# A change to a kernel

A Trainium2 kernel in raw Bass. Each change is traced through the code before it is run; then its result is given, and at the end why.

## The inputs

From the reference program:

~~~python
D_MODEL = 1024
BATCH = 1
SEQ = 256
DEPTH = 2
ATTN_HEADS = 16
HEAD_DIM = 64
ATTN_WIDTH = ATTN_HEADS * HEAD_DIM
IDX_HEADS = 8
IDX_DIM = 64
IDX_SCALE = (IDX_HEADS ** -0.5) * (IDX_DIM ** -0.5)
TOPK_MAX = 256
Q_BLOCK = 128
ROPE_THETA = 10000.0
D_INNER = 2 * D_MODEL
SSM_HEAD_DIM = 64
SSM_HEADS = D_INNER // SSM_HEAD_DIM
SSM_GROUPS = 4
HEADS_PER_GROUP = SSM_HEADS // SSM_GROUPS
D_STATE = 128
SSM_CONV = 4
SSM_CHUNK = 256
XBC_WIDTH = D_INNER + 2 * SSM_GROUPS * D_STATE
D_FF = 2816
FFN_CONV = 3
EPS = 1e-6
SPLITS = (ATTN_WIDTH, ATTN_WIDTH, ATTN_WIDTH, IDX_HEADS * IDX_DIM, IDX_DIM, IDX_HEADS,
          D_INNER, XBC_WIDTH, SSM_HEADS, D_MODEL, D_MODEL)
IN_WIDTH = sum(SPLITS)
SPLIT_POINTS = tuple(int(v) for v in np.cumsum(SPLITS)[:-1])
DEPTH_2 = 1
N_HEADS = D_MODEL // HEAD_DIM
N_MOBA = N_HEADS // 4
N_FOX = (N_HEADS - N_MOBA) // 2
N_DIL = N_HEADS - N_MOBA - N_FOX
N_ALIBI = N_MOBA + N_DIL
MOBA_BLOCK = 256
MOBA_TOPK = 3
MOBA_QCHUNK = 32
def setup_inputs(seed=0):
    out = dict(first_inputs(seed))
    for name, value in second_inputs(seed + 1).items():
        if name != "x":
            out[name + "_2"] = value
    return out
def setup_inputs(seed=0):
    import zlib
    import numpy as np
    out = dict(_drawn_inputs(seed))
    spreads = {}
    factors = {'q_norm_g': 7.449,
     'k_norm_g': 7.283,
     'ssm_conv_b': 8.0,
     'd_skip': 3.242,
     'ffn_conv_b': 8.0,
     'attn_norm_2': 2.978,
     'q_gain_2': 6.313,
     'k_gain_2': 6.254,
     'out_gain_2': 4.468,
     'mlp_norm_2': 3.542}
    for name, (base, spread) in spreads.items():
        noise = np.random.default_rng([zlib.crc32(name.encode()), seed]).standard_normal(out[name].shape)
        drawn = base * np.exp(spread * noise) if base else spread * noise
        out[name] = __import__('jax').numpy.asarray(drawn.astype(out[name].dtype))
    for name, factor in factors.items():
        out[name] = (out[name] * factor).astype(out[name].dtype)
    return out
~~~

## The kernel

This version passes the check below. Parts that the changes do not touch are left out, as marked.

~~~python
import math
from contextlib import ExitStack
import numpy as np
import concourse.bass as bass
from concourse import mybir
ds = bass.ds
P = 128
SEQ, D, DEPTH = 256, 1024, 2
TT = SEQ // P
KT = D // P
HEADS, HD = 16, 64
IDX_HEADS = 8
# ... lines 13 to 28 left out
U_IDX, U_XBC, U_Z, U_Q, U_K, U_V = 0, 3, 15, 23, 27, 31
U_GA, U_GM, U_SO, U_AO, U_OUT, U_UP, U_DN = 35, 39, 43, 47, 51, 55, 77
XBC_ORDER = (8, 9, 10, 11, 0, 1, 2, 3, 4, 5, 6, 7)
DN_CHUNKS, DN2_CHUNKS, SO_CHUNKS = 6, 8, 4
NG = U_DN + 4
V_G, V_OUT, V_UP, V_DN = 12, 14, 18, 34
RING = 4
CHUNK = 4 * 256
def parts(u0, u1, n=2):
# ... lines 38 to 47 left out
ADA_FIRST = 2 * KT
ADA_BLOCKS = [(0, 2), (0, 3), (0, 4), (0, 5), (1, 0), (1, 1), (1, 2), (1, 3), (1, 4), (1, 5)]
def chunk_at(l, u, p):
    return l * NCH + POS[l][u, p]
# ... lines 52 to 82 left out
class Banks:
    def __init__(self, new_bank, new_sem, name, per_layer):
        self.bank = [new_bank(f"{name}_bank{b}") for b in range(2)]
# ... lines 86 to 88 left out
    def use(self, l, i):
        b = i % 2
        return b, l * ((self.per_layer + 1 - b) // 2) + i // 2
def build(nc, x_t, c_col, pos, consts, alibi, params, b_ada, params2, rows2, w_ada0, w_ada, stream, out):
# ... lines 93 to 95 left out
    with ctx:
        def sb(name, shape, dt=f32):
            return ctx.enter_context(nc.sbuf_tensor(name, shape, dt))
# ... lines 99 to 101 left out
        w_hi = sb("w_hi", [P, RING, CHUNK], f32r)
        w_lo = sb("w_lo", [P, RING, CHUNK], f32r)
        XT = sb("residual", [P, KT, SEQ])
# ... lines 105 to 112 left out
        gain = sb("gain", [P, KT])
        ident_b = sb("ident_b", [P, P], bf16)
        maskT_b = sb("maskT_b", [P, P], bf16)
        ones = sb("ones", [P, P])
# ... lines 117 to 121 left out
        rs = sb("rstd_row", [P, 2, SEQ])
        probs = sb("probs", [P, 2, CW])
        probsT = sb("probsT", [P, 2, CW])
        keep_bias = sb("keep_bias", [P, CW])
        work = sb("work", [P, 4, 512])
        small = sb("small", [P, 256])
        root = sb("head_root", [P, 3, 32])
# ... lines 129 to 134 stand in the diff
        neg_cs = sb("neg_cs", [P, TT, 32])
        a_row = work[0:32, 2, 0:SEQ]
        cs_row = sb("cs_row", [P, SEQ])
        cs_split = sb("cs_split", [P, SEQ], f32r)
# ... lines 139 to 141 left out
        q_squares = work[:, 2:4, 0:SEQ]
# ... lines 143 to 156 left out
        HH = sb("h_hi", [P, KT, SEQ], f32r)
        HL = sb("h_lo", [P, KT, SEQ], f32r)
        region = overlay(
# ... lines 160 to 170 left out
            [("pad_ada", [P, KT * SEQ], f32), ("ada_first", [P, ADA_FIRST, D], f32)],
            [("pad_o", [P, 56 * SEQ], f32), ("o_tok", [P, TT, D], f32)],
            [("pad_s", [P, 72 * SEQ], f32), ("sq", [P, KT, SEQ], f32)])
        (qkv, iq, iqT, ik, ikT, idx_relu, idx_score, idx_left, xs, bc, zg) = region[0]
        (_, qT, kT), (gates, _, OTH, OTL, YBH, YBL, xdt), (FH, FL), (F2H, F2L) = region[1:5]
        (_, alibi_sb, fox_bias, rows2_sb, g2), (_, ada_first), (_, o_mix), (_, sq) = region[5:]
        ident = cst[:, slice(*CST["ident"])]
        causal = cst[:, slice(*CST["causal"])]
# ... lines 179 to 185 left out
        gemm_read = [sem("gemm_read0"), sem("gemm_read1")]
        S = Banks(bank, sem, "score", 60)
        T = Banks(bank, sem, "turn", 45)
        O = Banks(bank, sem, "outp", 22)
        mod_ps = S.bank[1][:, CW:CW + 2 * KT]
        shift_ps = T.bank[1][:, 0:KT]
# ... lines 192 to 195 left out
        O_N1, O_Y, O_AT, O_N2 = 0, 1, 17, 21
# ... lines 197 to 200 left out
        hi_ready, lo_ready, chunk_done = sem("hi_ready"), sem("lo_ready"), sem("chunk_done")
        ada_full = [sem("ada_full0"), sem("ada_full1")]
        ada_used, ada_summed, c_silu = sem("ada_used"), sem("ada_summed"), sem("c_silu")
        c_full, x_full, shift_ready = sem("c_full"), sem("x_full"), sem("shift_ready")
        first_full = [sem(f"first_full{i}") for i in range(ADA_FIRST // 2)]
        first_used = sem("first_used")
        in_full, prm_full, tab_full, out_full = sem("in_full"), sem("prm_full"), sem("tab_full"), sem("out_full")
        set_up, c_ready, sin_arg, sin_done = sem("set_up"), sem("c_ready"), sem("sin_arg"), sem("sin_done")
        sq_ready, x_root, h_scaled, h_hi_ready, h_ready = (
            sem("sq_ready"), sem("x_root"), sem("h_scaled"), sem("h_hi_ready"), sem("h_ready"))
        idx_rot, relu_done = sem("idx_rot"), sem("relu_done")
        qk_squared, qk_sum, qk_root, q_rot, k_rot = sem("qk_squared"), sem("qk_sum"), sem("qk_root"), sem("q_rot"), sem("k_rot")
# ... lines 213 to 215 left out
        max_ready, exp_done, o_ready, o_full = sem("max_ready"), sem("exp_done"), sem("o_ready"), sem("o_full")
        oT_hi_ready, oT_ready = sem("oT_hi_ready"), sem("oT_ready")
        g_ready, y_done = sem("g_ready"), sem("y_done")
        y_gated, y_sq, y_root, y_scaled, y_hi, y_ready = (
            sem("y_gated"), sem("y_sq"), sem("y_root"), sem("y_scaled"), sem("y_hi"), sem("y_ready"))
# ... lines 221 to 223 left out
        og_in, og_root, sig_done = sem("og_in"), sem("og_root"), sem("sig_done")
# ... lines 225 to 228 left out
        def gemm_use(l, o):
            n = l * NG + o
            return n % 2, n // 2
        def gemm_of(l, o):
            return gemm[gemm_use(l, o)[0]]
        def ada_tile(l, stage, i):
            return 48 * l + {"scan": 0, "attention": 16, "down": 32}[stage] + i
        def ada_column(n):
            l, m = ADA_BLOCKS[n]
            return 48 * l + 8 * m
# ... lines 239 to 251 left out
        def _(sp):
# ... lines 253 to 268 left out
            sp.dma_start(XT[:], x_t.rearrange("(k p) t -> p k t", p=P)).then_inc(x_full, 16)
# ... lines 270 to 283 left out
            for g in range(N_CHUNKS):
# ... lines 285 to 291 left out
                if l < DEPTH and c == NCH - 1:
                    for o in range(U_DN - 2, U_DN):
                        b, k = gemm_use(l, o)
                        sp.wait_ge(gemm_read[b], k + 1)
# ... lines 296 to 298 left out
                if l == DEPTH and c == 7:
                    sp.wait_ge(chunk_done, DEPTH * NCH)
                    sp.wait_ge(h_ready, (2 * DEPTH + 1) * KT)
# ... lines 302 to 304 left out
            for j in range(4):
                b, k = gemm_use(DEPTH, V_DN + j)
                sp.wait_ge(gemm_read[b], k + 1)
                sp.dma_start(o3[:, 2 * j:2 * j + 2, :], XT[:, 2 * j:2 * j + 2, :]).then_inc(out_full, 16)
            sp.wait_ge(out_full, 64)
        @block.gpsimd
        def _(pool):
            for g in range(N_CHUNKS):
# ... lines 313 to 316 left out
                if g >= RING:
                    pool.wait_ge(chunk_done, g - RING + 1)
                nc.gpsimd.tensor_tensor(w_lo[:, s, 0:n], w_raw[:, s, 0:n], w_hi[:, s, 0:n].bitcast(f32),
                                        ALU.subtract).then_inc(lo_ready, 1)
        @block.scalar
        def _(act):
            A = nc.scalar.activation
            def high(g):
# ... lines 325 to 330 left out
                if g >= RING:
                    act.wait_ge(chunk_done, g - RING + 1)
                A(w_hi[:, s, 0:n], w_raw[:, s, 0:n], ACT.Copy).then_inc(hi_ready, 1)
            def ahead(l, chunks):
                for u, p in chunks:
                    high(chunk_at(l, u, p) + RING)
            def unit_done(l, u):
                act.wait_ge(chunk_done, unit_end(l, u))
                return gemm_of(l, u), gemm_read[gemm_use(l, u)[0]]
            def square(j, summed=None):
                if summed:
                    b, k = gemm_use(summed[0], summed[1] + j)
                    act.wait_ge(gemm_read[b], k + 1)
                A(sq[:, 2 * j:2 * j + 2, :], XT[:, 2 * j:2 * j + 2, :], ACT.Square).then_inc(sq_ready, 1)
            def sum_root(l, which):
# ... lines 346 to 352 stand in the diff
                    act.wait_ge(h_scaled, n * KT + kt + 1)
                    if bias is None:
                        A(HH[:, kt, :], sq[:, kt, :], ACT.Copy).then_inc(h_hi_ready, 1)
                    else:
                        A(HH[:, kt, :], sq[:, kt, :], ACT.Identity, bias=bias[:, kt:kt + 1]).then_inc(h_hi_ready, 1)
            def norm(l, which, bias):
                sum_root(l, which)
                h_high(l, which, bias)
            def residual_units(l, u0):
                chunks = crossed(u0) + parts(u0 + 2, u0 + 4)
# ... lines 363 to 377 stand in the diff
                    if squared and 0 < j < 3:
                        square(j - 1, (l, u0))
            def head_exp(l, h):
# ... lines 381 to 385 left out
            def attention(l):
                t0 = T_AT if l < DEPTH else T2_AT
                for p in range(HEADS // 2):
# ... lines 389 to 392 left out
                    if l < DEPTH and p < 7:
                        ahead(l, [(U_SO + p // 2, 2 * (p % 2)), (U_SO + p // 2, 2 * (p % 2) + 1)])
                    turn_evac(l, 2 * p, t0)
                if l < DEPTH:
                    ahead(l, [(U_SO + 3, 2), (U_SO + 3, 3)])
            def y_high(l, hf):
                hi = YBH if hf else HH
                if not hf:
                    act.wait_ge(chunk_done, unit_end(l, U_SO - 1))
# ... lines 402 to 404 left out
            def decayed_exp(l, h):
                b, k = S.use(l, S_SSM + h)
# ... lines 407 to 409 left out
            def turn_round(l, i, dst, r):
                b, k = T.use(l, i)
                act.wait_ge(T.full[b], k + 1)
                A(dst[:, 2 * r:2 * r + 2, :], T.bank[b][:], ACT.Copy).then_inc(T.read[b], 1)
            def turn_evac(l, h, t0):
                b, k = T.use(l, t0 + h)
                act.wait_ge(T.full[b], k + 1)
                A(probsT[:, h % 2, :], T.bank[b][:, 0:CW], ACT.Copy).then_inc(T.read[b], 1)
            def turn_qk(l, t0):
                for r in range(0, 8, 2):
                    b, k = T.use(l, t0 + r)
# ... lines 421 to 424 left out
            def square_y(l, f):
# ... lines 426 to 429 left out
                A(work[:, f % 4, SEQ:2 * SEQ], zg[:, f, :], ACT.Square).then_inc(y_sq, 1)
            def turn_o(l, t0):
                for r in range(4):
                    b, k = T.use(l, t0 + r)
                    act.wait_ge(T.full[b], k + 1)
                    A(OTH[:, 2 * r:2 * r + 2, :], T.bank[b][:], ACT.Copy).then_inc(oT_hi_ready, 1)
            act.wait_ge(c_full, 16)
            A(small[:, 0:KT], c_act[:], ACT.Tanh, scale=0.5).then_inc(c_ready, 1)
# ... lines 438 to 445 left out
            act.wait_ge(shift_ready, 1)
            h_high(0, 0, mod[:, 0, 0:KT])
            for l in range(DEPTH):
# ... lines 449 to 452 left out
                A(small[:, 0:64], small[:, 0:64], ACT.Exp).then_inc(sp_exp, 1)
                A(small[:, 128:160], prm[:, slice(*PRM["alog"])], ACT.Exp).then_inc(sp_exp, 1)
                def conv_silu(i):
                    b, k = gemm_use(l, U_XBC + i)
                    act.wait_ge(gemm_read[b], k + 1)
# ... lines 458 to 460 left out
                for i in range(12):
                    u, v = U_XBC + i, XBC_ORDER[i]
                    ahead(l, parts(u, u + 1))
# ... lines 464 to 472 left out
                    if 2 <= i < 6:
                        for h in range(2 * i - 4, 2 * i - 2):
                            b, k = S.use(l, S_IDX + h)
# ... lines 476 to 478 left out
                for i in range(8):
                    ahead(l, parts(U_Z + i, U_Z + i + 1))
# ... lines 481 to 496 left out
                def late_parts(chunks):
                    for u, p in chunks:
                        ahead(l, [(u, p)])
                        if p:
                            late_unit(u)
                def y_roots(hf):
# ... lines 503 to 509 stand in the diff
                    ahead(l, [scan_part(h)])
                    if h % 2:
                        token_square(U_Q + h // 2)
                        if h > 1:
                            square_y(l, h // 2 - 1)
# ... lines 515 to 521 stand in the diff
                    late_parts([scan_part(h)])
                    if 18 <= h < 22:
                        turn_round(l, T_Q + h - 18, qT, h - 18)
                    if 25 <= h < 29:
# ... lines 526 to 535 left out
                def mix_high(j):
                    act.wait_ge(mix_ready, l * 4 + j + 1)
                    A(HH[:, 2 * j:2 * j + 2, :], gates[:, 0, 2 * j:2 * j + 2, :], ACT.Copy, scale=0.5).then_inc(mix_hi, 1)
                ahead(l, crossed(U_AO) + [(U_AO + 2, 0)])
                mix_high(0)
                mix_high(1)
                ahead(l, [(U_AO + 2, 1), (U_AO + 3, 0)])
                mix_high(2)
                ahead(l, [(U_AO + 3, 1)])
                mix_high(3)
                residual_units(l, U_OUT)
                norm(l, 1, mod[:, l, 24:32])
                def up_gate(i):
                    b, k = gemm_use(l, U_UP + i)
                    act.wait_ge(gemm_read[b], k + 1)
                    if i >= 4:
                        act.wait_ge(up_ready, l * FT + i - 3)
                    A(work[:, i % 4, 0:SEQ], conv[:, i % 2, SEQ:2 * SEQ], ACT.Silu).then_inc(up_silu, 1)
                def up_high(i):
                    act.wait_ge(up_prod, l * FT + i + 1)
                    A(FH[:, i, :], work[:, i % 4, 0:SEQ], ACT.Copy).then_inc(up_hi, 1)
                for u in range(U_UP, U_DN):
                    i = u - U_UP
                    n = l * FT + i
                    ahead(l, crossed(u)[0:3] if i == 0 else crossed(u - 1)[3:] if i == 1 else parts(u, u + 1))
# ... lines 561 to 575 left out
                down_units(l, U_DN, DN_CHUNKS, True)
            l = DEPTH
            norm(l, 0, None)
            for u in range(0, V_G + 2):
                ahead(l, crossed(u)[0:3] if u == 0 else crossed(u - 1)[3:] if u == 1 else parts(u, u + 1))
                unit_done(l, u)
                if u < V_G:
                    i, j = u // 4, u % 4
                    A(qkv[:, i, :, 256 * j:256 * j + 256], gemm[u % 2][:].rearrange("p (t n) -> p t n", t=TT),
                      ACT.Copy).then_inc(gemm_read[u % 2], 1)
                else:
                    a, n = (0, 256) if u == V_G else (256, G_COLS - 256)
                    A(g2[:, :, a:a + n], gemm[u % 2][:].rearrange("p (t n) -> p t n", t=TT)[:, :, 0:n],
                      ACT.Copy).then_inc(gemm_read[u % 2], 1)
# ... lines 590 to 603 stand in the diff
            def up2_high(i):
                b, k = gemm_use(l, V_UP + i)
                act.wait_ge(gemm_read[b], k + 1)
                A(F2H[:, 2 * i:2 * i + 2, :], work[:, i % 4, :], ACT.Copy).then_inc(up_hi, 1)
            for u in range(V_UP, V_DN):
                i = u - V_UP
                ahead(l, crossed(u)[0:3] if i == 0 else crossed(u - 1)[3:] if i == 1 else parts(u, u + 1))
                unit_done(l, u)
                if i >= 2:
                    b, k = gemm_use(l, u - 2)
                    act.wait_ge(gemm_read[b], k + 1)
# ... lines 615 to 617 left out
            up2_high(V_DN - V_UP - 1)
            down_units(l, V_DN, DN2_CHUNKS, False)
        @block.vector
        def _(dve):
            V = nc.vector
            def stt(out, in0, scalar, in1, op0, op1):
                return V.scalar_tensor_tensor(out=out, in0=in0, scalar=scalar, in1=in1, op0=op0, op1=op1)
            def mods(a, n, ps):
                V.tensor_tensor(mod_flat[:, a:a + n], ps, bada[:, a:a + n], ALU.add)
            def ada(i):
                dve.wait_ge(ada_full[i % 2], 16 * (i // 2 + 1))
                acc, k = ada_acc[:, (i // KT) % 2, :], i % KT
                if k == 0:
                    if i >= 2 * KT:
                        dve.wait_ge(ada_summed, i // KT - 1)
                    V.tensor_scalar(acc, ada_w[:, i % 2, :], c_act[:, 0:1], None, ALU.mult).then_inc(ada_used, 1)
                else:
# ... lines 635 to 649 stand in the diff
                n = 2 * l + which
                if scale_col is None:
                    V.tensor_copy(gain[:], g_col)
                else:
                    stt(gain[:], scale_col, 1.0, g_col, ALU.add, ALU.mult)
# ... lines 655 to 681 stand in the diff
                n = TT * heads * 32
                views = [w[:, i, 0:n].rearrange("p (t h e) -> p t h e", t=TT, e=32) for i in range(4)]
                t = [tab[i].unsqueeze(2).to_broadcast([P, TT, heads, 32]) for i in range(4)]
                x = [src[:, :, :, 0:32], src[:, :, :, 32:64]]
                dve.drain()
                for i, half in enumerate((0, 1, 1, 0)):
                    ins = V.tensor_tensor(views[i], x[half], t[i], ALU.mult)
                return ins, views
            def rope_sums(dst, views):
                dve.drain()
                V.tensor_tensor(dst[:, :, :, 0:32], views[0], views[1], ALU.subtract)
# ... lines 693 to 695 left out
            def unit_done(l, u):
                dve.wait_ge(chunk_done, unit_end(l, u))
                return gemm_of(l, u), gemm_read[gemm_use(l, u)[0]]
            def qk_norm(l, i, g_row):
                r = small[:, 64 + 32 * i:96 + 32 * i]
                for tt in range(TT):
                    x = qkv[:, i, tt, :]
                    for hf in range(2):
                        dve.drain()
                        V.tensor_tensor(work[:, hf, :], x[:, 512 * hf:512 * hf + 512], x[:, 512 * hf:512 * hf + 512], ALU.mult)
                        dve.drain()
                        V.tensor_reduce(out=r[:, 16 * tt + 8 * hf:16 * tt + 8 * hf + 8],
                                        in_=work[:, hf, :].rearrange("p (h e) -> p h e", e=HD), axis=AX.X, op=ALU.add)
                dve.drain()
                V.tensor_scalar(r, r, 1.0 / HD, EPS, ALU.mult, ALU.add).then_inc(qk_sum, 1)
                dve.wait_ge(qk_root, DEPTH + i + 1)
                r, v = root[:, i, :], r
                rsqrt(r, v, work[:, 0, 0:32])
# ... lines 714 to 723 left out
            def softplus(x, u, n, sign):
                z, z2, s = small[:, 160:160 + n], work[:, 3, 0:n], work[:, 3, 64:64 + n]
# ... lines 726 to 753 left out
            def attention(l, bias_of, between):
# ... lines 755 to 759 left out
                def normalise(q4):
                    b, k = O.use(l, o0 + q4)
                    dve.wait_ge(o_full, 6 * l + 2 + q4)
# ... lines 763 to 769 left out
                    ins.then_inc(O.read[b], 1)
# ... lines 771 to 797 left out
            def turn_o(l, t0):
                for r in range(4):
                    b, k = T.use(l, t0 + r)
                    dve.wait_ge(oT_hi_ready, l * 4 + r + 1)
                    V.tensor_tensor(OTL[:, 2 * r:2 * r + 2, :], T.bank[b][:].rearrange("p (k t) -> p k t", k=2),
                                    OTH[:, 2 * r:2 * r + 2, :].bitcast(f32), ALU.subtract).then_inc(T.read[b], 1)
            def mix_down(l, j):
                dve.wait_ge(mix_hi, l * 4 + j + 1)
                stt(HL[:, 2 * j:2 * j + 2, :], gates[:, 0, 2 * j:2 * j + 2, :], 0.5,
                    HH[:, 2 * j:2 * j + 2, :].bitcast(f32), ALU.mult, ALU.subtract).then_inc(mix_low, 1)
            def add_to_x(l, o, j, g_col):
# ... lines 809 to 812 left out
                ins.then_inc(gemm_read[b], 1)
# ... lines 814 to 818 left out
            V.tensor_scalar(c_act[:], small[:, 0:KT], 0.5, None, ALU.mult).then_inc(c_silu, 1)
# ... lines 820 to 850 left out
            dve.wait_ge(first_used, KT)
            mods(KT, KT, mod_ps[:, KT:2 * KT])
            for l in range(DEPTH):
# ... lines 854 to 872 left out
                stt(small[:, 0:64], d2, -1.0, d2, ALU.mult, ALU.min).then_inc(sp_in, 1)
# ... lines 874 to 877 left out
                def conv_taps(i):
# ... lines 879 to 888 left out
                    ins.then_inc(gemm_read[b], 1)
# ... lines 890 to 943 left out
                for i in range(12):
# ... lines 945 to 947 left out
                    if i == 0:
                        dve.wait_ge(sp_exp, 2 * l + 2)
                        softplus(d2, small[:, 0:64], 64, 1)
                        V.scalar_tensor_tensor(out=small[:, 0:64].rearrange("p (t h) -> p t h", t=TT), in0=dt_s[:], scalar=-1.0,
                                               in1=bc3(small[:, 128:160], 32, TT), op0=ALU.mult, op1=ALU.mult).then_inc(a_ready, 1)
# ... lines 953 to 988 left out
                def y_gate(f):
# ... lines 990 to 993 left out
                    stt(work[:, f % 2, 0:SEQ], xs[:, f, :], col("skip", f), O.bank[b][:, 0:SEQ], ALU.mult, ALU.add
                        ).then_inc(O.read[b], 1)
                    dve.drain()
                    V.tensor_tensor(zg[:, f, :], work[:, f % 2, 0:SEQ], zg[:, f, :], ALU.mult).then_inc(y_gated, 1)
# ... lines 998 to 1016 left out
                def y_scale(f):
                    stt(zg[:, f, :], zg[:, f, :], col("ssmn", f), rs[:, f // 4 % 2, :], ALU.mult, ALU.mult).then_inc(y_scaled, 1)
                def y_low(f):
                    hi, lo = (YBH, YBL) if f >= 8 else (HH, HL)
                    dve.wait_ge(y_hi, l * 16 + f + 1)
                    V.tensor_tensor(lo[:, f % 8, :], zg[:, f, :], hi[:, f % 8, :].bitcast(f32), ALU.subtract).then_inc(y_ready, 1)
                dve.wait_ge(conv_act, (l + 1) * 12)
                for u in (U_Z + 6, U_Z + 7):
                    b, k = gemm_use(l, u)
                    dve.wait_ge(gemm_read[b], k + 1)
# ... lines 1027 to 1043 left out
                dve.wait_ge(qk_root, l + 1)
# ... lines 1045 to 1047 left out
                for h in range(16, 32):
                    decay(h)
                    if h == 16:
                        dve.wait_ge(y_root, 4 * l + 2)
# ... lines 1052 to 1055 left out
                    if 21 <= h < 23:
                        x = qkv[:, 1, h - 21, :].rearrange("p (h e) -> p h e", e=HD)
                        r = root[:, 1, 16 * (h - 21):16 * (h - 21) + 16]
# ... lines 1059 to 1067 left out
                dve.wait_ge(y_root, 4 * l + 4)
                rsqrt(rs[:, 0:2, :], work[:, 0:2, 0:SEQ], work[:, 2:4, 0:SEQ])
# ... lines 1070 to 1075 left out
                def ssm_output(j):
                    bank_u, read = unit_done(l, U_SO + j)
                    g = flat(gates[:, 1, 2 * j:2 * j + 2, :])
                    stt(g, g, 1.0, bank_u[:], ALU.add, ALU.mult).then_inc(read, 1)
# ... lines 1080 to 1091 left out
                for j in range(4):
                    bank_u, read = unit_done(l, U_AO + j)
                    g = flat(gates[:, 0, 2 * j:2 * j + 2, :])
                    stt(g, g, 1.0, bank_u[:], ALU.add, ALU.mult).then_inc(read, 1)
                    dve.drain()
                    V.tensor_tensor(g, g, flat(gates[:, 1, 2 * j:2 * j + 2, :]), ALU.add).then_inc(mix_ready, 1)
# ... lines 1098 to 1103 stand in the diff
                norm(l, 1, col("norm2", 0, KT), mod[:, l, 32:40], mod[:, l, 24:32])
                def up_product(i):
                    dve.wait_ge(up_silu, l * FT + i + 1)
                    dve.drain()
                    w = work[:, i % 4, 0:SEQ]
                    V.tensor_tensor(w, w, conv[:, i % 2, 0:SEQ], ALU.mult).then_inc(up_prod, 1)
                def up_low(i):
                    dve.wait_ge(up_hi, l * FT + i + 1)
                    V.tensor_tensor(FL[:, i, :], work[:, i % 4, 0:SEQ], FH[:, i, :].bitcast(f32), ALU.subtract).then_inc(up_ready, 1)
                for u in range(U_UP, U_DN):
                    i = u - U_UP
                    b, k = gemm_use(l, u)
                    dve.wait_ge(up_first, l * FT + i + 1)
                    for d in range(1, FFN_CONV):
                        if d > 1:
                            dve.drain()
                        for j in range(2):
                            o = j * SEQ
                            c = conv[:, i % 2, o + d:o + SEQ]
                            ins = stt(c, gemm[b][:, o:o + SEQ - d], col("ffnw", (2 - d) * 2 * FT + j * FT + i), c, ALU.mult, ALU.add)
                    ins.then_inc(gemm_read[b], 1)
# ... lines 1125 to 1134 left out
                for j in range(4):
# ... lines 1136 to 1138 left out
                    dve.wait_ge(chunk_done, unit_end(l, U_DN + j))
                    add_to_x(l, U_DN + j, j, mod[:, l, 40:48])
                if l + 1 < DEPTH:
                    dve.wait_ge(ada_summed, 6 * l + 6)
                    mods(ada_column(6 * l + 4), 2 * KT, mod_ps)
# ... lines 1144 to 1147 left out
            for i in range(2):
                for b in range(2):
                    k = gemm_use(l, 4 * i + 2 + b)[1]
                    dve.wait_ge(gemm_read[b], k + 1)
# ... lines 1152 to 1157 left out
            dve.wait_ge(gemm_read[b], k + 1)
# ... lines 1159 to 1204 left out
            dve.wait_ge(og_root, 1)
            rsqrt(root[:, 2, 0:6], small[:, 0:6], work[:, 0, 0:6])
            for tt in range(TT):
                for i, (a, e) in enumerate(spans):
                    stt(o_tok[:, tt, a:e], o_tok[:, tt, a:e], root[:, 2, 3 * tt + i:3 * tt + i + 1], rows2_sb[:, 2, a:e],
# ... lines 1210 to 1216 left out
            for j in range(4):
                dve.wait_ge(chunk_done, unit_end(l, V_OUT + j))
                add_to_x(l, V_OUT + j, j, None)
            norm(l, 1, prm2[:, KT:2 * KT], None, None)
            def up2_low(i):
                dve.wait_ge(up_hi, DEPTH * FT + i + 1)
                V.tensor_tensor(F2L[:, 2 * i:2 * i + 2, :].rearrange("p k t -> p (k t)"), work[:, i % 4, :],
                                F2H[:, 2 * i:2 * i + 2, :].rearrange("p k t -> p (k t)").bitcast(f32), ALU.subtract
                                ).then_inc(up_ready, 1)
            for u in range(V_UP, V_DN):
                i = u - V_UP
                b, k = gemm_use(l, u)
# ... lines 1229 to 1231 left out
                stt(work[:, i % 4, :], gemm[b][:], 0.0, conv[:, i % 2, :], ALU.max, ALU.mult).then_inc(gemm_read[b], 1)
                if i >= 1:
                    up2_low(i - 1)
            up2_low(V_DN - V_UP - 1)
            for j in range(4):
                dve.wait_ge(chunk_done, unit_end(l, V_DN + j))
                add_to_x(l, V_DN + j, j, None)
        @block.tensor
        def _(pe):
            M = nc.tensor.matmul
            def products(passes, first, last):
                for i, (o, a, b) in enumerate(passes):
                    ins = M(o, a, b, start=first and i == 0, stop=last and i == len(passes) - 1, skip_group_check=True)
                return ins
            def weights(g):
                pe.wait_ge(hi_ready, g + 1)
# ... lines 1248 to 1253 stand in the diff
                wh = w_hi[:, s, 0:n].rearrange("p (k n) -> p k n", n=256)
                wl = w_lo[:, s, 0:n].rearrange("p (k n) -> p k n", n=256)
                passes = []
                for j in range(2):
                    o = out[:, j * SEQ:(j + 1) * SEQ]
                    c = slice(j * P, (j + 1) * P)
                    for k in range(kts):
                        passes += [(o, wh[:, k, c], xh[:, k0 + k, :]), (o, wh[:, k, c], xl[:, k0 + k, :]),
                                   (o, wl[:, k, c], xh[:, k0 + k, :])]
                products(passes, first, last).then_inc(chunk_done, 1)
            def token_chunk(g, out, xh, xl, k0, first, last):
                s, n = weights(g)
                w = n // 4
                wh = w_hi[:, s, 0:n].rearrange("p (k n) -> p k n", k=4)
                wl = w_lo[:, s, 0:n].rearrange("p (k n) -> p k n", k=4)
                passes = []
                for j in range(TT):
                    o = out[:, j * 256:j * 256 + w]
                    c = slice(j * P, (j + 1) * P)
                    for k in range(4):
                        passes += [(o, xh[:, k0 + k, c], wh[:, k, :]), (o, xh[:, k0 + k, c], wl[:, k, :]),
                                   (o, xl[:, k0 + k, c], wh[:, k, :])]
                products(passes, first, last).then_inc(chunk_done, 1)
            def part(l, u, p, chunk, xh, xl, n=2, k0=None):
                b, k = gemm_use(l, u)
                if p == 0 and k:
                    pe.wait_ge(gemm_read[b], k)
                chunk(chunk_at(l, u, p), gemm[b], xh, xl, 4 * p if k0 is None else k0, p == 0, p == n - 1)
            def unit(l, u, chunk, xh, xl):
                part(l, u, 0, chunk, xh, xl)
                part(l, u, 1, chunk, xh, xl)
            def crossed_units(l, u, chunk, xh, xl, signal, first, second):
                for p, ready in ((0, first), (1, second)):
                    pe.wait_ge(signal, ready)
                    part(l, u, p, chunk, xh, xl)
                    part(l, u + 1, p, chunk, xh, xl)
            def take(pair, l, i):
                b, k = pair.use(l, i)
                if k:
                    pe.wait_ge(pair.read[b], k)
                return b, pair.bank[b]
            def arrived(pair, l, i):
                b, k = pair.use(l, i)
                pe.wait_ge(pair.read[b], k + 1)
            def ada_first_column(a):
# ... lines 1299 to 1301 left out
                for k in range(KT):
                    out = mod_ps[:, a:a + 1] if a >= KT else shift_ps[:, a:a + 1]
                    ins = M(out, ada_first[:, i, k * P:(k + 1) * P], c_act[:, k:k + 1], start=k == 0, stop=k == KT - 1)
                ins.then_inc(first_used, 1)
            def ada_sum(n, out):
                pe.wait_ge(ada_used, KT * n + KT)
# ... lines 1308 to 1326 stand in the diff
                    ins = nc.tensor.transpose(out[0:rows, c:c + n], src, ident[0:n, 0:n])
                ins.then_inc(T.full[b], 1)
            def turn_token(l, i, x, r):
                turn(l, i, [(j * SEQ + tt * P, P, x[:, tt, 256 * r + j * P:256 * r + j * P + P], P)
# ... lines 1331 to 1336 left out
            def attention(l):
                s0, t0, o0 = (S_AT, T_AT, O_AT) if l < DEPTH else (S2_AT, T2_AT, O2_AT)
                def scores(p):
                    (b0, even), (b1, odd) = take(S, l, s0 + 2 * p), take(S, l, s0 + 2 * p + 1)
                    if l < DEPTH and p in (1, 6):
                        ada_sum(6 * l + 1 + p // 6, even[:, CW:CW + KT])
                    lo, hi = slice(0, HD), slice(HD, P)
# ... lines 1344 to 1347 left out
                def values(h):
                    arrived(T, l, t0 + h)
                    i = o0 + h // 4
                    b, k = O.use(l, i)
                    if h % 4 == 0:
                        take(O, l, i)
# ... lines 1354 to 1356 left out
                    M(O.bank[b][:, c:c + HD], pT[:, 0:P], v[:, 0, :], start=True, stop=True)
                    M(O.bank[b][:, c + HD:c + P], pT[:, P:2 * P], v[:, 0, :], start=True, stop=False)
                    ins = M(O.bank[b][:, c + HD:c + P], pT[:, 2 * P:CW], v[:, 1, :], start=False, stop=True)
                    if h % 4 == 3:
                        ins.then_inc(o_full, 1)
                def so_part(i):
                    p = i % SO_CHUNKS
                    pe.wait_ge(y_ready, l * 16 + 4 * p + 4)
                    x = (HH, HL) if p < 2 else (YBH, YBL)
                    part(l, U_SO + i // SO_CHUNKS, p, feature_chunk, *x, n=SO_CHUNKS, k0=4 * (p % 2))
# ... lines 1367 to 1381 left out
                values(HEADS - 1)
                if l < DEPTH:
                    so_part(15)
            pe.wait_ge(c_silu, 1)
# ... lines 1386 to 1399 stand in the diff
                    lo, hi = slice(0, HD), slice(HD, P)
                    M(even[:, 0:P], iqT[lo, p, 0:P], ikT[lo, 0:P], start=True, stop=True)
                    M(odd[:, 0:P], iqT[hi, p, 0:P], ikT[hi, 0:P], start=True, stop=True)
                    M(even[:, P:CW], iqT[lo, p, P:SEQ], ikT[lo, :], start=True, stop=True).then_inc(S.full[b0], 1)
                    M(odd[:, P:CW], iqT[hi, p, P:SEQ], ikT[hi, :], start=True, stop=True).then_inc(S.full[b1], 1)
                def group_product(g):
                    pe.wait_ge(conv_act, l * 12 + 4)
                    b, o = take(S, l, S_CB + g)
# ... lines 1408 to 1413 left out
                for i in range(12):
                    unit(l, U_XBC + i, feature_chunk, HH, HL)
# ... lines 1416 to 1425 left out
                    elif i == 6:
                        pe.wait_ge(a_ready, l + 1)
                        turn(l, T_A, [(tt * P, 32, small[:, 32 * tt:32 * tt + 32], P) for tt in range(TT)])
                    else:
                        if i < 11:
                            group_product(i - 7)
                        else:
                            pe.wait_ge(cs_ready, l + 1)
                            b, o = take(T, l, T_CS)
# ... lines 1435 to 1437 left out
                for i in range(8):
                    unit(l, U_Z + i, feature_chunk, HH, HL)
# ... lines 1440 to 1520 left out
                for r, p in ((1, 0), (3, 1)):
                    arrived(T, l, T_OT + r)
                    part(l, U_AO, p, feature_chunk, OTH, OTL)
# ... lines 1524 to 1546 stand in the diff
            turn(l, T2_A, [(tt * P, N_FOX, small[:, 240 + N_FOX * tt:240 + N_FOX * (tt + 1)], P) for tt in range(TT)])
            pe.wait_ge(k_rot, l + 1)
            pe.wait_ge(cs_ready, l + 1)
            for i in range(N_FOX):
                b, o = take(S, l, S2_FOX + i)
                M(o[:, 0:SEQ], ident[:, i:i + 1].to_broadcast([P, P]), cs_row[:, :], start=True, stop=True).then_inc(S.full[b], 1)
            turn_tokens(l, T2_QK, lambda r: qkv[:, r // 4, :, 256 * (r % 4):256 * (r % 4) + 256], 8)
            for r in range(6, 8):
                arrived(T, l, T2_QK + r)
            attention(l)
# ... lines 1557 to 1566 stand in the diff
                for c in range(DN2_CHUNKS):
                    if j == 0:
                        pe.wait_ge(up_ready, DEPTH * FT + 2 * c + 2)
                    part(l, V_DN + j, c, feature_chunk, F2H, F2L, DN2_CHUNKS)
# ... lines 1571 to 1586 left out
    return consts.astype(np.float32), np.stack(alibi, axis=1).astype(np.float32)
def stream_of(w_in, w_attn_o, w_ssm_o, w_out, w_up, w_down, w_in_2, w_out_2, w_up_2, w_down_2):
    parts = []
    def chunk(w, row_tile, kts, c0, width):
# ... lines 1591 to 1594 left out
    for l in range(DEPTH):
        w = w_in[l]
        cols = {U_IDX: iq, U_IDX + 1: iq + 256}
# ... lines 1598 to 1602 left out
        for u, p in ORDER:
            if u == U_IDX + 2:
                chunk(narrow, 4 * p, 4, 0, 104)
            elif u < U_SO:
                chunk(w, 4 * p, 4, cols[u], 256)
            elif u < U_AO:
                chunk(w_ssm_o[l], 4 * p, 4, 256 * (u - U_SO), 256)
# ... lines 1610 to 1628 left out
def kernel(x, c, positions, w_ada, b_ada, norm1_g, w_in, q_norm_g, k_norm_g, ssm_conv_w, ssm_conv_b, dt_bias, a_log,
# ... lines 1630 to 1633 left out
    def tiles(a):
# ... lines 1635 to 1661 left out
    args, ins = [], {}
# ... lines 1663 to 1669 left out
~~~

## The check

Each version is built for the chip and then run in the instruction-level simulator with its race detector on. The run must end, and the outputs must be finite and agree with the reference within bounds. A version can fail by a data race, a semaphore race, a deadlock, NaN or inf, wrong values, a read of memory that it has not written, or a refusal by the build. The simulator fills memory that was never written with NaN and refuses most reads of bytes that still belong to an earlier tile. The race detector takes semaphore waits and drains, with what follows from them, as order. Queue order serves between TensorE's matmuls and transposes, except in the row-tile case below; on another engine it does not order a compute instruction's write after an earlier compute instruction's read, whatever the distance. It also counts as data races, when nothing orders them, two engines on one PSUM bank and 32-partition quadrant, reads included; two matmuls from different row tiles of one tiling mode into one bank and quadrant; and two Pool instructions in which different Q7 cores both read or both write the same 16 partitions, the cores being counted from each operand's start partition. A wait on an engine's compute instruction covers its earlier compute instructions. Most reads of SBUF or PSUM bytes last written under another tensor's name are refused, padding included.

## Change 1, to the kernel above

~~~diff
--- before.py
+++ after.py
@@ -129,6 +129,7 @@
         neg_max = sb("neg_max", [P, HEADS, TT])
         q_scale = sb("q_scale", [P, HEADS, TT])
         row_sum = sb("row_sum", [P, HEADS, TT])
+        table = sb("table", [P, 1])
         row_inv = sb("row_inv", [P, HEADS, TT])
         iw = sb("idx_w", [P, TT, IDX_HEADS])
         dt_s = sb("dt", [P, TT, 32])
@@ -346,7 +347,7 @@
                 i = (O_N2 if which else O_N1) if l < DEPTH else (O2_N2 if which else O2_N1)
                 b, k = O.use(l, i)
                 act.wait_ge(O.read[b], k + 1)
-                A(rs[:, 0, :], rs[:, 1, :], ACT.Sqrt).then_inc(x_root, 1)
+                A(rs[:, 0, :], rs[:, 1, :], ACT.Abs_reciprocal_sqrt).then_inc(x_root, 1)
             def h_high(l, which, bias):
                 n = 2 * l + which
                 for kt in range(KT):
@@ -363,15 +364,19 @@
                 ahead(l, chunks[0:5])
                 square(0, (l, u0))
                 square(1, (l, u0))
-                ahead(l, chunks[5:7])
+                ahead(l, chunks[5:6])
                 square(2, (l, u0))
+                ahead(l, chunks[6:7])
+                A(table[:], ones[:, 0:1], ACT.Abs_reciprocal_sqrt)
                 square(3, (l, u0))
                 ahead(l, chunks[7:8])
             def down_units(l, u0, chunks, squared):
                 for j in range(4):
                     for p in range(chunks):
+                        if squared and j == 3 and p == 1:
+                            square(2, (l, u0))
+                            A(table[:], ones[:, 0:1], ACT.Abs_reciprocal_sqrt)
                         if squared and j == 3 and p == chunks - 1:
-                            square(2, (l, u0))
                             square(3, (l, u0))
                         if chunk_at(l, u0 + j, p) + RING < N_CHUNKS:
                             ahead(l, [(u0 + j, p)])
@@ -503,7 +508,7 @@
                     for gi in range(2):
                         b, k = T.use(l, T_SUM[2 * hf + gi])
                         act.wait_ge(T.read[b], k + 1)
-                        A(rs[:, gi, :], work[:, gi, 0:SEQ], ACT.Sqrt).then_inc(y_root, 1)
+                        A(rs[:, gi, :], work[:, gi, 0:SEQ], ACT.Abs_reciprocal_sqrt).then_inc(y_root, 1)
                 act.wait_ge(ncs_ready, l + 1)
                 for h in range(16):
                     decayed_exp(l, h)
@@ -515,7 +520,7 @@
                 square_y(l, 7)
                 late_parts(LATE[0:3])
                 act.wait_ge(qk_sum, l + 1)
-                A(root[:, 0:2, :].rearrange("p a b -> p (a b)"), small[:, 64:128], ACT.Sqrt).then_inc(qk_root, 1)
+                A(root[:, 0:2, :].rearrange("p a b -> p (a b)"), small[:, 64:128], ACT.Abs_reciprocal_sqrt).then_inc(qk_root, 1)
                 y_roots(0)
                 for h in range(16, 32):
                     decayed_exp(l, h)
@@ -590,14 +595,14 @@
                 if u == 8 or u == 12:
                     i = u // 12
                     act.wait_ge(qk_sum, DEPTH + i + 1)
-                    A(root[:, i, :], small[:, 64 + 32 * i:96 + 32 * i], ACT.Sqrt).then_inc(qk_root, 1)
+                    A(root[:, i, :], small[:, 64 + 32 * i:96 + 32 * i], ACT.Abs_reciprocal_sqrt).then_inc(qk_root, 1)
             act.wait_ge(sp_in, l + 1)
             A(small[:, 0:2 * N_FOX], small[:, 0:2 * N_FOX], ACT.Exp).then_inc(sp_exp, 1)
             turn_qk(l, T2_QK)
             attention(l)
             A(g2[:, :, N_FOX:], g2[:, :, N_FOX:], ACT.Sigmoid).then_inc(sig_done, 1)
             act.wait_ge(og_in, 1)
-            A(root[:, 2, 0:6], small[:, 0:6], ACT.Sqrt).then_inc(og_root, 1)
+            A(root[:, 2, 0:6], small[:, 0:6], ACT.Abs_reciprocal_sqrt).then_inc(og_root, 1)
             turn_o(l, T2_OT)
             residual_units(l, V_OUT)
             norm(l, 1, None)
@@ -635,15 +640,11 @@
                     dve.drain()
                     stt(acc, ada_w[:, i % 2, :], c_act[:, k:k + 1], acc, ALU.mult, ALU.add).then_inc(ada_used, 1)
             def rsqrt(r, v, w):
-                V.reciprocal(r, r)
-                dve.drain()
-                V.tensor_tensor(w, r, r, ALU.mult)
+                stt(w, r, -0.5, r, ALU.mult, ALU.mult)
                 dve.drain()
                 V.tensor_tensor(w, w, v, ALU.mult)
                 dve.drain()
-                V.tensor_scalar(w, w, -0.5, 1.5, ALU.mult, ALU.add)
-                dve.drain()
-                ins = V.tensor_tensor(r, r, w, ALU.mult)
+                ins = stt(r, w, 1.5, r, ALU.add, ALU.mult)
                 dve.drain()
                 return ins
             def norm(l, which, g_col, scale_col, shift):
@@ -655,27 +656,29 @@
                 i = (O_N2 if which else O_N1) if l < DEPTH else (O2_N2 if which else O2_N1)
                 b, k = O.use(l, i)
                 dve.wait_ge(o_full, 6 * l + (6 if which else 1))
-                if l < DEPTH and which:
-                    mods(ada_column(6 * l + 3), KT, O.bank[b][:, SEQ:SEQ + KT])
                 V.tensor_scalar(rs[:, 1, :], O.bank[b][:, 0:SEQ], 1.0 / D, EPS, ALU.mult, ALU.add).then_inc(O.read[b], 1)
                 dve.wait_ge(x_root, n + 1)
                 dve.drain()
                 rsqrt(rs[:, 0, :], rs[:, 1, :], work[:, 0, 0:SEQ])
-                for half in range(2):
-                    tiles = range(4 * half, 4 * half + 4)
-                    for kt in tiles:
-                        stt(sq[:, kt, :], XT[:, kt, :], gain[:, kt:kt + 1], rs[:, 0, :], ALU.mult, ALU.mult).then_inc(h_scaled, 1)
-                    if n == 0 and half == 0:
-                        dve.wait_ge(first_used, ADA_FIRST)
-                        mods(0, KT, shift_ps)
-                        dve.drain().then_inc(shift_ready, 1)
-                    for kt in tiles:
-                        dve.wait_ge(h_hi_ready, n * KT + kt + 1)
-                        if shift is None:
-                            V.tensor_tensor(HL[:, kt, :], sq[:, kt, :], HH[:, kt, :].bitcast(f32), ALU.subtract).then_inc(h_ready, 1)
-                        else:
-                            stt(HL[:, kt, :], sq[:, kt, :], shift[:, kt:kt + 1], HH[:, kt, :].bitcast(f32),
-                                ALU.add, ALU.subtract).then_inc(h_ready, 1)
+                def scaled(kt):
+                    stt(sq[:, kt, :], XT[:, kt, :], gain[:, kt:kt + 1], rs[:, 0, :], ALU.mult, ALU.mult).then_inc(h_scaled, 1)
+                def low(kt):
+                    dve.wait_ge(h_hi_ready, n * KT + kt + 1)
+                    if shift is None:
+                        V.tensor_tensor(HL[:, kt, :], sq[:, kt, :], HH[:, kt, :].bitcast(f32), ALU.subtract).then_inc(h_ready, 1)
+                    else:
+                        stt(HL[:, kt, :], sq[:, kt, :], shift[:, kt:kt + 1], HH[:, kt, :].bitcast(f32),
+                            ALU.add, ALU.subtract).then_inc(h_ready, 1)
+                scaled(0)
+                scaled(1)
+                if n == 0:
+                    dve.wait_ge(first_used, ADA_FIRST)
+                    mods(0, KT, shift_ps)
+                    dve.drain().then_inc(shift_ready, 1)
+                for kt in range(KT):
+                    if kt + 2 < KT:
+                        scaled(kt + 2)
+                    low(kt)
             def bc3(ap, n, m):
                 return ap.unsqueeze(1).to_broadcast([P, m, n])
             def rope_products(src, heads, tab, w):
@@ -1098,6 +1101,8 @@
                     if j:
                         mix_down(l, j - 1)
                 mix_down(l, 3)
+                dve.wait_ge(ada_summed, 6 * l + 4)
+                mods(ada_column(6 * l + 3), KT, O.bank[O.use(l, O_N2)[0]][:, SEQ:SEQ + KT])
                 for j in range(4):
                     dve.wait_ge(chunk_done, unit_end(l, U_OUT + j))
                     add_to_x(l, U_OUT + j, j, mod[:, l, 16:24])
@@ -1248,6 +1253,27 @@
                 pe.wait_ge(lo_ready, g + 1)
                 l = min(g // NCH, DEPTH)
                 return g % RING, chunk_words(l, g - l * NCH)
+            def feature_tile(g, out, xh, xl, kt, k):
+                s, n = weights(g)
+                wh = w_hi[:, s, 0:n].rearrange("p (k n) -> p k n", n=256)
+                wl = w_lo[:, s, 0:n].rearrange("p (k n) -> p k n", n=256)
+                passes = []
+                for j in range(2):
+                    o = out[:, j * SEQ:(j + 1) * SEQ]
+                    c = slice(j * P, (j + 1) * P)
+                    passes += [(o, wh[:, k, c], xh[:, kt, :]), (o, wh[:, k, c], xl[:, kt, :]), (o, wl[:, k, c], xh[:, kt, :])]
+                return passes
+            def token_tile(g, out, xh, xl, kt, k):
+                s, n = weights(g)
+                w = n // 4
+                wh = w_hi[:, s, 0:n].rearrange("p (k n) -> p k n", k=4)
+                wl = w_lo[:, s, 0:n].rearrange("p (k n) -> p k n", k=4)
+                passes = []
+                for j in range(TT):
+                    o = out[:, j * 256:j * 256 + w]
+                    c = slice(j * P, (j + 1) * P)
+                    passes += [(o, xh[:, kt, c], wh[:, k, :]), (o, xh[:, kt, c], wl[:, k, :]), (o, xl[:, kt, c], wh[:, k, :])]
+                return passes
             def feature_chunk(g, out, xh, xl, k0, first, last):
                 s, n = weights(g)
                 kts = n // 256
@@ -1308,19 +1334,39 @@
                 for j in range(KT):
                     ins = M(out[:, j:j + 1], ada_acc[:, n % 2, j * P:(j + 1) * P], ones[:, 0:1], start=True, stop=True)
                 ins.then_inc(ada_summed, 1)
-            def square_sum_x(l, which):
+            def square_sums(l, which, tiles):
                 i = (O_N2 if which else O_N1) if l < DEPTH else (O2_N2 if which else O2_N1)
-                b, out = take(O, l, i)
-                if l < DEPTH and which:
-                    ada_sum(6 * l + 3, out[:, SEQ:SEQ + KT])
-                for kt in range(KT):
+                b, k = O.use(l, i)
+                out = O.bank[b]
+                if tiles[0] == 0:
+                    take(O, l, i)
+                for kt in tiles:
                     if kt % 2 == 0:
                         pe.wait_ge(sq_ready, (2 * l + which) * 4 + kt // 2 + 1)
                     ins = M(out[:, 0:SEQ], ones[:, 0:P], sq[:, kt, :], start=kt == 0, stop=kt == KT - 1)
-                ins.then_inc(o_full, 1)
-            def from_norm(l, which, u, chunk):
+                if tiles[-1] == KT - 1:
+                    ins.then_inc(o_full, 1)
+            def last_unit(l, u, xh, xl, n, norm_l, which):
+                for p in range(n):
+                    if p == n - 1:
+                        square_sums(norm_l, which, range(KT - 2))
+                    part(l, u, p, feature_chunk, xh, xl, n)
+                square_sums(norm_l, which, range(KT - 2, KT))
+            def from_norm(l, which, u, tile_of, chunk):
                 n = (2 * l + which) * KT
-                crossed_units(l, u, chunk, HH, HL, h_ready, n + KT // 2, n + KT)
+                for v in (u, u + 1):
+                    b, k = gemm_use(l, v)
+                    if k:
+                        pe.wait_ge(gemm_read[b], k)
+                for kt in range(KT // 2):
+                    pe.wait_ge(h_ready, n + kt + 1)
+                    for v in (u, u + 1):
+                        ins = products(tile_of(chunk_at(l, v, 0), gemm_of(l, v), HH, HL, kt, kt), kt == 0, False)
+                        if kt == KT // 2 - 1:
+                            ins.then_inc(chunk_done, 1)
+                pe.wait_ge(h_ready, n + KT)
+                part(l, u, 1, chunk, HH, HL)
+                part(l, u + 1, 1, chunk, HH, HL)
             def turn(l, i, blocks):
                 b, out = take(T, l, i)
                 for c, rows, src, n in blocks:
@@ -1386,14 +1432,12 @@
             for a in range(KT, 2 * KT):
                 ada_first_column(a)
                 if a == KT + 5:
-                    square_sum_x(0, 0)
+                    square_sums(0, 0, range(KT))
             for a in range(KT):
                 ada_first_column(a)
             pe.wait_ge(set_up, 1)
             for l in range(DEPTH):
-                if l:
-                    square_sum_x(l, 0)
-                from_norm(l, 0, U_IDX, token_chunk)
+                from_norm(l, 0, U_IDX, token_tile, token_chunk)
                 unit(l, U_IDX + 2, token_chunk, HH, HL)
                 def index_pair(p):
                     (b0, even), (b1, odd) = take(S, l, S_IDX + 2 * p), take(S, l, S_IDX + 2 * p + 1)
@@ -1524,23 +1568,25 @@
                     part(l, U_AO + 1, p, feature_chunk, OTH, OTL)
                 for u in range(U_AO + 2, U_OUT):
                     unit(l, u, feature_chunk, OTH, OTL)
+                ada_sum(6 * l + 3, take(O, l, O_N2)[1][:, SEQ:SEQ + KT])
                 crossed_units(l, U_OUT, feature_chunk, HH, HL, mix_low, 4 * l + 2, 4 * l + 4)
-                for u in range(U_OUT + 2, U_UP):
-                    unit(l, u, feature_chunk, HH, HL)
-                square_sum_x(l, 1)
-                from_norm(l, 1, U_UP, feature_chunk)
+                unit(l, U_OUT + 2, feature_chunk, HH, HL)
+                last_unit(l, U_OUT + 3, HH, HL, 2, l, 1)
+                from_norm(l, 1, U_UP, feature_tile, feature_chunk)
                 for u in range(U_UP + 2, U_DN):
                     unit(l, u, feature_chunk, HH, HL)
                 for j in range(4):
                     for c in range(DN_CHUNKS):
                         if j == 0:
                             pe.wait_ge(up_ready, l * FT + min(4 * c + 4, FT))
+                        if (j, c) == (3, DN_CHUNKS - 1):
+                            square_sums(l + 1, 0, range(KT - 2))
                         part(l, U_DN + j, c, feature_chunk, FH, FL, DN_CHUNKS)
                         if l + 1 < DEPTH and j >= 2 and c == 4:
                             ada_sum(6 * l + 2 + j, mod_ps[:, KT * (j - 2):KT * (j - 1)])
+                square_sums(l + 1, 0, range(KT - 2, KT))
             l = DEPTH
-            square_sum_x(l, 0)
-            from_norm(l, 0, 0, token_chunk)
+            from_norm(l, 0, 0, token_tile, token_chunk)
             for u in range(2, V_OUT):
                 unit(l, u, token_chunk, HH, HL)
             pe.wait_ge(a_ready, l + 1)
@@ -1557,10 +1603,9 @@
             pe.wait_ge(o_ready, l + 1)
             turn_tokens(l, T2_OT, lambda r: qkv[:, 0, :, 256 * r:256 * r + 256], 4)
             crossed_units(l, V_OUT, feature_chunk, OTH, OTL, oT_ready, 1, 1)
-            for u in range(V_OUT + 2, V_UP):
-                unit(l, u, feature_chunk, OTH, OTL)
-            square_sum_x(l, 1)
-            from_norm(l, 1, V_UP, feature_chunk)
+            unit(l, V_OUT + 2, feature_chunk, OTH, OTL)
+            last_unit(l, V_OUT + 3, OTH, OTL, 2, l, 1)
+            from_norm(l, 1, V_UP, feature_tile, feature_chunk)
             for u in range(V_UP + 2, V_DN):
                 unit(l, u, feature_chunk, HH, HL)
             for j in range(4):
~~~

### Trace

1. Hunks in order.
 - `table` [P,1] fp32 is added: 4 bytes per partition.
 - Five ACT sites change `Sqrt` to `Abs_reciprocal_sqrt` (x_root, y_root, both qk_root, og_root).
 - `residual_units` and `down_units` issue `square(2)` earlier and add an ACT write of `table`.
 - `rsqrt` loses the reciprocal, its drain, and a later op with its drain.
 - DVE `norm` drops the `mods` of block 6l+3 and interleaves `scaled` with `low`. That `mods` moves in front of the U_OUT adds, behind `ada_summed >= 6l+4`.
 - PE gains `feature_tile`, `token_tile`, `square_sums`, `last_unit` and a per-tile `from_norm`. `ada_sum(6l+3)` moves before U_OUT.

2. `table`: is `ones` written before ACT reads it? The first read is in layer 0's residual units. By then ACT has waited on DVE and PE signals that follow the `ones` matmuls in the square sums. Can one `table` write race the next? `square(3)` increments `sq_ready` after it, PE answers with `o_full`, DVE with `h_scaled`, and ACT waits on that, so successive writes are ordered. Nobody reads `table`.

3. Arithmetic of `rsqrt`, with r ≈ v^-1/2 from ACT. `stt(w, r, -0.5, r, mult, mult)` gives -0.5r². Times v gives -0.5r²v. `stt(r, w, 1.5, r, add, mult)` gives r(1.5-0.5vr²), the Newton step. All five printed roots feed this form. EPS keeps v positive in the visible sums. The Trainium skill warns of accuracy for `Rsqrt` and `Reciprocal`; it does not say anything about this function.

4. The removed drain: w is now written by the first instruction, so is an earlier DVE read of w still open?
 - In `norm`, `dve.drain()` stands just before the call.
 - In `qk_norm`, `work[:,0]` is last read by `tensor_reduce`; a drain and `qk_sum`/`qk_root` follow.
 - og waits `og_root`, which follows `og_in`.
 - The y calls use `work[:,2:4,0:SEQ]` behind `y_root`. ACT issues that after `T.read` of the sums, a DVE increment that covers earlier DVE work. Lines 1052 to 1055 and 1059 to 1067 are left out, so what sits between that increment and the second call cannot be checked.
 The visible sites close.

5. ACT squares, residual. `chunks` is four crossed, then (u2,0),(u2,1),(u3,0),(u3,1). After `chunks[5:6]`, `square(2)` waits for `gemm_read` of u2, which needs only chunk 5. PE in `last_unit` runs (u3,0), then `square_sums(range(6))`, needing three squares. ACT then runs `ahead` on chunk 6, whose `high` waits for (u3,0), already done. `square(3)` waits for u3. PE does (u3,1), whose high part was made four chunks earlier, before the last two tiles. No cycle.

6. Down. At j=3, p=1 ACT has already waited for chunk (3,0) inside `ahead`, so unit 2 is finished and DVE adds it. Squares 0 and 1 were issued at j=1 and j=2, so the order stays 0,1,2,3. Before c=5 PE waits for `sq_ready` 4·2(l+1)+3; ACT gives it at p=1. At p=5 `square(3)` waits for unit 3, whose chunk 5 was converted at p=1. PE then runs chunk 5 and kt 6 and 7. Both layers call with `squared` True, and l=1 feeds norm (2,0).

7. O bank for the early sums. `use(l+1,0)` for l=0 gives bank 0, k=11. Bank 0 has 11 uses per layer (i=0,2,...,20), so `take` waits for the last normalise. Between the two groups of tiles PE writes a gemm bank only; the `ada_sum` at c=4 goes to `mod_ps` in S and comes before. Only kt=0 has start, so the accumulation is kept.

8. Moved `ada_sum(6l+3)`. `use(l,21)` is bank 1, k=11l+10, so `take` waits for i=19 to be read. `ada_used` must reach 8(6l+4): tiles 24 to 31 of the layer, the attention stage by `ada_tile`. Formerly PE needed these by norm 2, and DVE's printed code from the U_AO loop to norm has no `ada` call, so they come earlier on DVE and it does not block. The count of sums is then 6l+4, matching the DVE wait. The column pairs with ADA_BLOCKS[3] and [9], whose readers are the U_DN adds.

9. Does `mods`, now ahead of `O.read`, collide with the square sums in the same bank? The first matmul waits for `sq_ready`. ACT's `square(0)` waited for `gemm_read` of U_OUT, and DVE's `add_to_x` that increments it stands after `mods`. That wait covers earlier DVE instructions, so the PSUM read is finished. The sums' start clears bits in the bank, as the skill's PSUM page states, and those data are already consumed.

10. `norm` on DVE. `scaled(0)`, `scaled(1)`, then `scaled(kt+2)` while kt≤5: eight increments. At kt=0 ACT needs `h_scaled` n·8+1, already given; at kt=7, n·8+8. `low(kt)` waits for `h_hi_ready`, which ACT gives after that scale, so `sq[kt]` is visible. For n=0, `shift_ready` comes after two scales, with a drain before `low(0)` reads `mod`; ACT's pending `shift_ready` wait is not needed by those scales. The `sq` overwrite follows `o_full`.

11. `from_norm`. Both `gemm_read` waits concern units already consumed before the norm. For kt=0..3 PE waits n+1..n+4, each implying that HH and HL tile kt are written. Start occurs only at kt=0, first pass; it clears the bank, and the j=1 half finds clear bits and overwrites. `chunk_done` is incremented once for u then once for u+1 at kt=3, matching crossed order. The second parts follow with start False. Four ring slots hold all four crossed chunks, converted before the norm by the preceding units' `ahead`; layer 0's start lies in left-out lines. `token_tile` uses w=256 and `feature_tile` n=256, the same weight views as the chunk functions.

12. HH reuse: h_high writes HH after `h_scaled`, hence after `o_full`. The latter is incremented after the last U_OUT chunk; matmuls complete in program order, so HH's old readers are finished.

13. Weighing: no printed line gives a failure. The riskiest new access is the uncovered `mods` read of O bank 1, closed by `act.wait_ge(gemm_read[b], k + 1)` in `square`. Remaining doubt is the lost drain in `rsqrt` at the y calls and acceptance of the new function. The forecast is that the version will pass.

Verdict before the run: it passes the check (chance of passing: 77 in 100).

### Result

The version passed the check. It also gave the right result on a Trainium2 chip.

## Why change 1 passed

A near version failed with a data race:

~~~text
PsumBankConflict: PSUM bank conflict (core 0): PE WRITE(outp_bank1) and the earlier DVE READ(outp_bank1) both use PSUM bank 7, partitions 0-31, and nothing orders them: the earlier instruction is DVE instruction #565 and engine PE is only synchronized with DVE instructions through #564.
Prior Instruction I-6651 : DVE TensorTensor wait:S[ada_summed]>=4 out=[dt.float32@mod_set+40:[[96, 128], [1, 8]]] in=[dt.float32@outp_bank1_set+256:[[512, 128], [1, 8]], dt.float32@b_ada_sb_set+40:[[96, 128], [1, 8]]] op=AluOpType.add 
[cut]
~~~

From that version to this one:

~~~diff
--- before.py
+++ after.py
@@ -650,8 +650,4 @@
             def norm(l, which, g_col, scale_col, shift):
                 n = 2 * l + which
-                if l < DEPTH and which:
-                    dve.wait_ge(ada_summed, 6 * l + 4)
-                    mods(ada_column(6 * l + 3), KT, O.bank[O.use(l, O_N2)[0]][:, SEQ:SEQ + KT])
-                    dve.drain()
                 if scale_col is None:
                     V.tensor_copy(gain[:], g_col)
@@ -1106,4 +1102,6 @@
                         mix_down(l, j - 1)
                 mix_down(l, 3)
+                dve.wait_ge(ada_summed, 6 * l + 4)
+                mods(ada_column(6 * l + 3), KT, O.bank[O.use(l, O_N2)[0]][:, SEQ:SEQ + KT])
                 for j in range(4):
                     dve.wait_ge(chunk_done, unit_end(l, U_OUT + j))
~~~

The riskiest place is the shared output bank. PE writes the modulation sum into columns `SEQ:SEQ + KT` of the `O_N2` bank, DVE reads it in `mods`, and PE's square sums write columns `0:SEQ` of the same bank. Here `mods` stands before the U_OUT adds. Every `add_to_x` ends in an increment of `gemm_read`. ACT's `square` waits `act.wait_ge(gemm_read[b], k + 1)` before raising `sq_ready`, and PE waits `sq_ready` before its sums. A wait on a DVE instruction covers earlier ones, so the read is closed before the first square-sum matmul.

In the near version `mods` stood in `norm`, after the last add. PE's chain through `sq_ready` then reached DVE only as far as the adds. That agrees with the message: PE is synchronized "through #564", while the `ada_summed` read is #565. The cut message does not say which matmul the PE write is. It is likely one of tiles 6 and 7, because tiles 0 to 5 precede U_OUT's last `chunk_done`, for which DVE waited.

The deciding rule is the checker's: two engines on one bank and quadrant need order, reads included, even at disjoint columns. The Trainium skill's page "PSUM — Partial Sum Buffer" reports the same collision on the chip. The near version was not run there; this version gave the right result on it.

The trace in hindsight. The forecast was right. Step 9 decided it: it asked about the moved `mods` read against the square sums and closed it through `gemm_read` and `sq_ready`, the order whose absence the near run reports. Recounted: `range(KT - 2)` is six tiles and needs three squares; eight `h_scaled` increments per norm; block 6l+3 needs 8(6l+4) `ada_used`. Steps 4, 8 and 11 rested partly on left-out lines: those before the second y call, the `ada` calls and layer 0's first conversions. The pass settles these for the simulator, and with them step 13's doubt about accepting `Abs_reciprocal_sqrt`, whose accuracy step 3 left open; the chip run gave the right result too.

To carry over. When accumulation into a PSUM bank is started earlier, check that every other engine's read of that bank and quadrant, at other columns too, either stands before the increment that the accumulating matmuls wait on, directly or through another engine, or comes behind a wait for the last of those matmuls, as with `o_full` here.
